# A change to a kernel

A Trainium2 kernel in raw Bass. Each change is traced through the code before it is run; then its result is given, and at the end why.

## The inputs

From the reference program:

~~~python
D_MODEL = 1024
BATCH = 1
SEQ = 1024
DEPTH = 1
DEC_BATCH = 1
DEC_SEQ = 64
PAST_LEN = 128
CHUNK = 64
SB_HEADS = 8
SB_HEAD_DIM = 128
SB_WIDTH = SB_HEADS * SB_HEAD_DIM
Q_BLOCK = 128
HG_HEADS = 8
HG_KEY_DIM = 128
HG_VAL_DIM = 128
HG_KEY_WIDTH = HG_HEADS * HG_KEY_DIM
HG_VAL_WIDTH = HG_HEADS * HG_VAL_DIM
HG_BLOCK = CHUNK // 4
LB_FLOOR = 1e-30
N_EXPERTS = 64
TOP_K = 8
N_GROUPS = 8
TOPK_GROUPS = 4
D_EXPERT = 256
D_SHARED = 256
ROUTE_SCALE = 2.5
EXPERT_BLOCK = 128
NEG_BIG = -1e9
ALPHA = (2 * DEPTH) ** 0.25
BETA = (8 * DEPTH) ** -0.25
LN_EPS = 1e-5
RMS_EPS = 1e-6
IN_SPLITS = (SB_WIDTH, SB_WIDTH, SB_WIDTH, HG_KEY_WIDTH, HG_KEY_WIDTH, HG_VAL_WIDTH, HG_VAL_WIDTH, D_MODEL, D_MODEL)
IN_WIDTH = sum(IN_SPLITS)
kernel_name = "stickbreak_hgrn2_moe_deepnorm_stream"
F32 = jnp.float32
_drawn_inputs = setup_inputs
def setup_inputs(seed: int = 0) -> dict:
    key = jax.random.key(seed)
    ks = jax.random.split(key, 24)
    def nrm(k, shape, scale):
        return jax.random.normal(k, shape, F32) * scale
    col_scale = jnp.asarray(np.concatenate(
        [np.full((s,), BETA if i in (2, 5) else 1.0, np.float32) for i, s in enumerate(IN_SPLITS)]))
    return {
        "x_prompt": nrm(ks[0], (BATCH, SEQ, D_MODEL), 1.0),
        "x_sample": nrm(ks[1], (DEC_BATCH, DEC_SEQ, D_MODEL), 1.0),
        "cache_sb_k": nrm(ks[2], (DEPTH, DEC_BATCH, PAST_LEN, SB_HEADS, SB_HEAD_DIM), 1.0),
        "cache_sb_v": nrm(ks[3], (DEPTH, DEC_BATCH, PAST_LEN, SB_HEADS, SB_HEAD_DIM), BETA),
        "state_hgrn": nrm(ks[4], (DEPTH, DEC_BATCH, HG_HEADS, HG_KEY_DIM, HG_VAL_DIM), 0.5),
        "ln_in_g": 1.0 + nrm(ks[5], (D_MODEL,), 0.02),
        "ln_in_b": nrm(ks[6], (D_MODEL,), 0.02),
        "w_in": nrm(ks[7], (DEPTH, D_MODEL, IN_WIDTH), D_MODEL ** -0.5) * col_scale,
        "w_out": nrm(ks[8], (DEPTH, SB_WIDTH, D_MODEL), SB_WIDTH ** -0.5 * BETA),
        "hg_norm": 1.0 + nrm(ks[9], (DEPTH, HG_VAL_DIM), 0.02),
        "hg_lb_logits": nrm(ks[10], (DEPTH, HG_KEY_WIDTH), 0.1),
        "ln1_g": 1.0 + nrm(ks[11], (DEPTH, D_MODEL), 0.02),
        "ln1_b": nrm(ks[12], (DEPTH, D_MODEL), 0.02),
        "w_router": nrm(ks[13], (DEPTH, D_MODEL, N_EXPERTS), D_MODEL ** -0.5),
        "router_bias": nrm(ks[14], (DEPTH, N_EXPERTS), 0.01),
        "w_exp_gate": nrm(ks[15], (DEPTH, N_EXPERTS, D_MODEL, D_EXPERT), D_MODEL ** -0.5),
        "w_exp_up": nrm(ks[16], (DEPTH, N_EXPERTS, D_MODEL, D_EXPERT), D_MODEL ** -0.5),
        "w_exp_down": nrm(ks[17], (DEPTH, N_EXPERTS, D_EXPERT, D_MODEL), D_EXPERT ** -0.5 * BETA),
        "w_sh_gate": nrm(ks[18], (DEPTH, D_MODEL, D_SHARED), D_MODEL ** -0.5),
        "w_sh_up": nrm(ks[19], (DEPTH, D_MODEL, D_SHARED), D_MODEL ** -0.5),
        "w_sh_down": nrm(ks[20], (DEPTH, D_SHARED, D_MODEL), D_SHARED ** -0.5 * BETA),
        "ln2_g": 1.0 + nrm(ks[21], (DEPTH, D_MODEL), 0.02),
        "ln2_b": nrm(ks[22], (DEPTH, D_MODEL), 0.02),
    }
def setup_inputs(seed=0):
    import zlib
    import numpy as np
    out = dict(_drawn_inputs(seed))
    spreads = {}
    factors = {'cache_sb_k': 3.578, 'state_hgrn': 8.0, 'hg_norm': 3.02, 'ln2_g': 2.749, 'ln2_b': 2.828}
    for name, (base, spread) in spreads.items():
        noise = np.random.default_rng([zlib.crc32(name.encode()), seed]).standard_normal(out[name].shape)
        drawn = base * np.exp(spread * noise) if base else spread * noise
        out[name] = __import__('jax').numpy.asarray(drawn.astype(out[name].dtype))
    for name, factor in factors.items():
        out[name] = (out[name] * factor).astype(out[name].dtype)
    return out
~~~

## The kernel

This version passes the check below. Parts that the changes do not touch are left out, as marked.

~~~python
from contextlib import ExitStack
import concourse.bass as bass
import numpy as np
from concourse import mybir
F32 = mybir.dt.float32
I32 = mybir.dt.int32
U32 = mybir.dt.uint32
F32R = mybir.dt.float32r
ACT = mybir.ActivationFunctionType
ALU = mybir.AluOpType
AX = mybir.AxisListType
P = 128
# ... lines 13 to 16 left out
NT = (T + P - 1) // P
HEADS = 8
HH = 4
# ... lines 20 to 36 left out
LEVELS = [1, 2, 4, 8, 16, 32, 64]
NL = len(LEVELS)
CHUNKS = [(0, 368), (368, 368), (736, 352)]
# ... lines 40 to 52 left out
class Phase:
    def __init__(self, nc, names, software_dma=()):
        self.nc, self.stack = nc, ExitStack()
        self.sems = [self.stack.enter_context(nc.semaphore(n)) for n in names.split()]
        self.queued = [self.sems[names.split().index(n)] for n in software_dma]
    def __enter__(self):
        self.block_ctx = self.nc.Block()
        return self.block_ctx.__enter__(), self.sems
    def __exit__(self, *a):
        self.block_ctx.__exit__(*a)
        self.nc.all_engine_barrier()
        for s in self.queued:
            self.nc.gpsimd.dma_reset(range(s.num, s.num + 1))
            self.nc.gpsimd.sem_clear(s)
        for s in self.sems:
            self.nc.sync.sem_clear(s)
        self.nc.all_engine_barrier()
        self.stack.close()
# ... lines 71 to 87 left out
def build(nc, a, o):
    ctx = ExitStack()
    with ctx:
        def sb(name, shape, dt=F32):
            return ctx.enter_context(nc.sbuf_tensor(name, shape, dt))
# ... lines 93 to 99 left out
        ps = ctx.enter_context(nc.psum_tensor("ps", [P, 8, 512], F32))
# ... lines 101 to 103 left out
        before = sb("before", [P, P])
# ... lines 105 to 111 left out
        with ExitStack() as mix_ctx:
# ... lines 113 to 117 left out
            masks = msb("masks", [P, NL + 1, P])
            lbc = msb("lbc", [P, 3, HEADS])
            mixer_constants(nc, a, tri, masks, lbc)
            with nc.Fori(0, HALVES) as half:
                with ExitStack() as c2:
# ... lines 123 to 128 left out
                    with nc.sbuf_tensor("levels", [P, NL + 2, T], F32) as levels:
# ... lines 130 to 136 left out
def constants(nc, ident, ones, before):
    with Phase(nc, "set_up") as (block, (set_up,)):
# ... lines 139 to 149 left out
def mixer_constants(nc, a, tri, masks, lbc):
    with Phase(nc, "memo pooled loaded dve act") as (block, (memo, pooled, loaded, dve_s, act_s)):
# ... lines 152 to 180 left out
        def _(pool):
# ... lines 182 to 192 left out
            for i, h in enumerate(LEVELS):
# ... lines 194 to 199 left out
def input_norm(nc, a, xn_d, ps, ident, xT, st):
    with ExitStack() as c:
# ... lines 202 to 204 left out
        with Phase(nc, "par_in x_in0 x_in1 dve_s var_ready root_ready y_ready t_done t_high t_low stored0 stored1") as (block, (
# ... lines 206 to 278 left out
def load_group(sp, a, w, half, cols, g):
    src = a["w_in"][0].rearrange("(k p) n -> p k n", p=P)[:, :, bass.ds(half * W512 + cols[g // 2] + g % 2 * GW, GW)]
# ... lines 281 to 299 left out
class Steps:
    def __init__(self, forms):
        self.list = []
        self.last = []
        for g, f in enumerate(x for form in forms for x in (form, form)):
# ... lines 305 to 315 left out
def project_step(pe, w, xT, ps, bank, g, f, i):
    for k in range(KT):
        if f == "T":
            c0, cw = CHUNKS[i[1]]
            e = i[0] * P - g % 2 * GW
            out, cols, toks = ps[:, bank, 0:cw], slice(e, e + P), slice(c0, c0 + cw)
# ... lines 322 to 328 left out
def products(pe, steps, w, xT, ps, banks, split, mm_done, read_done, lo=0):
    seen = set()
    for n, (g, f, i) in enumerate(steps.list):
# ... lines 332 to 338 left out
def project_qkv(nc, a, o, half, w, xT, ps, ident, qT, kT, v, room):
# ... lines 340 to 342 left out
    with ExitStack() as c:
        krow = room[:, :, :].rearrange("p h t -> p (h t)")[:, 0:2 * W512].rearrange("p (b n) -> p b n", b=2)
        with Phase(nc, "arrived rounded split mm_done act_read dve_read k_done k_copied v_out kout0 kout1") as (block, (
# ... lines 346 to 348 left out
            def _(sp):
                load_groups(sp, a, w, half, cols, arrived, split, 0, 6)
                hs = bass.ds(half * HH, HH)
# ... lines 352 to 380 left out
            def copy_out(eng, copy, me):
                for n, (g, f, i) in enumerate(steps.list):
# ... lines 383 to 385 left out
                    if f == "T":
                        c0, cw = CHUNKS[i[1]]
                        dst = (qT, kT)[g // 2][:, i[0], c0:c0 + cw]
# ... lines 389 to 418 left out
def attention(nc, a, half, w, ps, ident, tri, qT, kT, v, room, osb_d):
# ... lines 420 to 422 left out
    for s in range(2):
        for n, i in enumerate([u[1] for u in units if u[0] == s and u[4]]):
# ... lines 425 to 430 left out
    with ExitStack() as c:
        def sb(name, shape):
            return c.enter_context(nc.sbuf_tensor(name, shape, F32))
# ... lines 434 to 438 left out
        Z, C, O, X = (0, 1), (2, 3), (4, 5), 6
        with Phase(nc, "cache_in ct_done ct_copied z_done z_copied abs_done e_done l_done sp_done sp_masked c_done "
                       "arg_done w_done w_masked c_next o_done o_copied out0 out1 dve_s arrived rounded split") as (block, (
                cache_in, ct_done, ct_copied, z_done, z_copied, abs_done, e_done, l_done, sp_done, sp_masked, c_done,
                arg_done, w_done, w_masked, c_next, o_done, o_copied, out0, out1, dve_s, arrived, rounded, split)):
            outs = (out0, out1)
            diag = [n for n, u in enumerate(units) if u[3]]
            finals = [n for n, u in enumerate(units) if u[4]]
# ... lines 447 to 452 left out
            def _(sp):
                hs = bass.ds(half * HH, HH)
# ... lines 455 to 457 left out
                for n, f in enumerate(finals):
                    s, i = units[f][:2]
                    m = rows(i)
                    sp.wait_ge(o_copied, n + 1)
                    sp.dma_start(osb_d[bass.ds(half, 1), i * P:i * P + m, :].rearrange("a p n -> (a p) n"),
# ... lines 463 to 466 left out
            def _(pe):
# ... lines 468 to 504 left out
                def values(n):
# ... lines 506 to 508 left out
                    if u[3]:
                        pe.wait_ge(w_masked, diag.index(n) + 1)
                        k = tiles[u[0], u[1]]
                        if k:
                            f = [x for x in finals if x < n and units[x][0] == u[0]]
                            pe.wait_ge(o_copied, finals.index(f[-1]) + 1)
                    for h in range(HH):
                        vals = cv[:, h * P:(h + 1) * P] if u[2] < 0 else v[:kr, u[2], h * P:(h + 1) * P]
                        mm = pe.matmul(ps[:m, O[u[0]], h * P:(h + 1) * P], arg[:kr, n % 2, h * m:(h + 1) * m], vals,
                                       start=u[3] and h == 0, stop=u[4], skip_group_check=True)
                    mm.then_inc(o_done, 1)
# ... lines 520 to 530 left out
            def _(act):
# ... lines 532 to 534 left out
                def front(n):
                    u = units[n]
                    m, kr = shape(u)
                    w_ = HH * m
# ... lines 539 to 541 left out
                    act.activation(z[:kr, n % 2, 0:w_], ps[:kr, Z[n % 2], 0:w_], ACT.Copy, scale=SCALE).then_inc(z_copied, 1)
# ... lines 543 to 545 left out
                    act.activation(sp_[:kr, n % 2, 0:w_], sp_[:kr, n % 2, 0:w_], ACT.Exp, scale=-1.0).then_inc(e_done, 1)
                    act.wait_ge(e_done, n + 1)
                    act.activation(sp_[:kr, n % 2, 0:w_], sp_[:kr, n % 2, 0:w_], ACT.Ln, bias=1.0).then_inc(l_done, 1)
                def back(n):
                    u = units[n]
                    m, kr = shape(u)
                    w_ = HH * m
                    act.wait_ge(arg_done, n + 1)
                    act.activation(arg[:kr, n % 2, 0:w_], arg[:kr, n % 2, 0:w_], ACT.Exp).then_inc(w_done, 1)
# ... lines 555 to 560 left out
            def _(dve):
                ch = Chain(dve, dve_s)
                def front(n):
                    u = units[n]
                    m, kr = shape(u)
                    w_ = HH * m
# ... lines 567 to 569 left out
                    absolute(dve, sp_[:kr, n % 2, 0:w_], z[:kr, n % 2, 0:w_]).then_inc(abs_done, 1)
                def middle(n):
                    u = units[n]
                    m, kr = shape(u)
                    w_ = HH * m
                    dve.wait_ge(l_done, n + 1)
                    dve.scalar_tensor_tensor(out=sp_[:kr, n % 2, 0:w_], in0=z[:kr, n % 2, 0:w_], scalar=0.0,
                                             in1=sp_[:kr, n % 2, 0:w_], op0=ALU.max, op1=ALU.add).then_inc(sp_done, 1)
                def back(n):
                    u = units[n]
                    m, kr = shape(u)
                    w_ = HH * m
                    dve.wait_ge(c_done, n + 1)
                    if n >= 2:
                        dve.wait_ge(o_done, n - 1)
                    if u[3]:
                        ch(dve.tensor_tensor(arg[:kr, n % 2, 0:w_], z[:kr, n % 2, 0:w_], ps[:kr, C[u[0]], 0:w_], ALU.subtract))
                        dve.tensor_scalar(arg[:kr, n % 2, 0:w_], arg[:kr, n % 2, 0:w_], 0.0, None, ALU.min).then_inc(arg_done, 1)
                    else:
                        dve.tensor_tensor(arg[:kr, n % 2, 0:w_], z[:kr, n % 2, 0:w_], ps[:kr, C[u[0]], 0:w_],
                                          ALU.subtract).then_inc(arg_done, 1)
                def outputs(n):
# ... lines 592 to 595 left out
                    dve.wait_ge(o_done, n + 1)
                    if k >= 2:
                        dve.wait_ge(outs[k % 2], 16 * (k // 2))
                    dve.tensor_copy(ob[:m, k % 2, :], ps[:m, O[units[n][0]], :]).then_inc(o_copied, 1)
# ... lines 600 to 608 left out
            def _(pool):
                for k, n in enumerate(diag):
# ... lines 611 to 620 left out
                    w_ = view(arg[:kr, n % 2, :], m)
                    pool.tensor_tensor(w_, w_, below, ALU.mult).then_inc(w_masked, 1)
def project_hgrn(nc, a, half, w, xT, ps, lbc, qT, kT, bT, v):
    steps = Steps("TTR")
    BANKS = 8
    with ExitStack() as c:
# ... lines 627 to 629 left out
        with Phase(nc, "arrived rounded split mm_done act_read dve_s act_s") as (block, (
                arrived, rounded, split, mm_done, act_read, dve_s, act_s)):
            NS = len(steps.list)
            TURNS = 11
            SETUP = 2
            @block.sync
            def _(sp):
                load_groups(sp, a, w, half, HGRN_COLS, arrived, split, AHEAD, 6)
            @block.gpsimd
            def _(pool):
                steps.split(pool, w, arrived, rounded, split, mm_done, AHEAD, AHEAD)
            @block.tensor
            def _(pe):
                products(pe, steps, w, xT, ps, BANKS, split, mm_done, (act_read,), AHEAD)
            @block.scalar
            def _(act):
                n = 0
                def copy_out(lo, hi):
                    for n in range(lo, hi):
                        g, f, i = steps.list[n]
                        act.wait_ge(mm_done, n + 1)
                        if f == "T":
                            c0, cw = CHUNKS[i[1]]
                            act.activation((bT, qT)[g // 2][:, i[0], c0:c0 + cw], ps[:, n % BANKS, 0:cw],
                                           (ACT.Copy, ACT.Silu)[g // 2]).then_inc(act_read, 1)
                        else:
                            m = rows(i)
                            act.activation(v[:m, i, group_columns(g)], ps[:m, n % BANKS, 0:GW], ACT.Copy).then_inc(act_read, 1)
                def turn(*args, **kw):
                    nonlocal n
                    act.activation(*args, **kw).then_inc(act_s, 1)
                    n += 1
                    act.wait_ge(act_s, n)
                copied = 3
                copy_out(0, copied)
                for h in range(HH):
                    base = SETUP + TURNS * h
                    act.wait_ge(dve_s, base + 2)
                    turn(tmp[:, :], tmp[:, :], ACT.Exp, scale=-1.0)
                    turn(tmp[:, :], tmp[:, :], ACT.Ln, bias=1.0)
                    act.wait_ge(dve_s, base + 4)
                    turn(kT[:, h, :], kT[:, h, :], ACT.Exp)
                    act.wait_ge(dve_s, base + 7)
                    turn(tmp[:, :], tmp[:, :], ACT.Exp, scale=-1.0)
                    turn(tmp[:, :], tmp[:, :], ACT.Ln, bias=1.0)
                    copy_out(copied, copied + 7)
                    copied += 7
                copy_out(copied, NS)
            @block.vector
            def _(dve):
                ch = Chain(dve, dve_s)
                ch(dve.memset(keep[:, :], 1.0))
                ch(dve.memset(keep[:, 0:T:P], 0.0))
                for h in range(HH):
                    A = bT[:, h, :]
                    NLb = lbc[:, 2, bass.ds(half * HH + h, 1)]
                    om = lbc[:, 1, bass.ds(half * HH + h, 1)]
                    na = 5 * h
                    dve.wait_ge(act_read, 3 * h + 3)
                    ch(absolute(dve, tmp[:, :], A))
                    ch(dve.tensor_scalar(kT[:, h, :], A, 0.0, None, ALU.min))
                    dve.wait_ge(act_s, na + 2)
                    ch(dve.tensor_tensor(tmp[:, :], kT[:, h, :], tmp[:, :], ALU.subtract))
                    ch(dve.tensor_tensor(kT[:, h, :], tmp[:, :], A, ALU.subtract))
                    ch(dve.tensor_scalar(A, A, NLb, None, ALU.add))
                    ch(dve.scalar_tensor_tensor(out=low[:, :], in0=A, scalar=0.0, in1=tmp[:, :], op0=ALU.min,
                                                op1=ALU.subtract))
                    ch(absolute(dve, tmp[:, :], A))
                    dve.wait_ge(act_s, na + 5)
                    ch(dve.tensor_tensor(tmp[:, :], tmp[:, :], low[:, :], ALU.subtract))
                    ch(dve.tensor_scalar(tmp[:, :], tmp[:, :], 0.0, None, ALU.min))
                    ch(dve.tensor_tensor_scan(A, keep[:, :], tmp[:, :], 0.0, ALU.mult, ALU.add))
                    ch(dve.tensor_scalar(kT[:, h, :], kT[:, h, :], om, None, ALU.mult))
def hgrn(nc, a, o, half, ps, ident, masks, x, qT, kT, bT, v, ohg_d):
    PARTS = [(0, 512), (512, T - 512)]
    parts = [(h, *p) for h in range(HH) for p in PARTS]
    chunks = []
    for n, (h, c0, cw) in enumerate(parts):
        for c in range(c0, c0 + cw, P):
            chunks.append((n, h, c, min(P, T - c), c // P))
    NC = len(chunks)
# ... lines 711 to 716 stand in the diff
        pm = sb("pm", [P, 2, NL + 1, P])
        aT = sb("aT", [P, 2, P])
# ... lines 719 to 731 stand in the diff
                return 3 if k[4] == NT - 1 else (k[4] + 1) % 2
            def halves(n):
                h, c0, cw = parts[n]
                out = []
                for i, hw in enumerate(LEVELS):
                    w_ = cw // (2 * hw) * (2 * hw)
                    for side in range(2):
                        out.append((i, side, hw, c0, w_))
                return out
            def seg(ap, c0, w_, hw, side):
                return ap[:, c0:c0 + w_].rearrange("p (g u) -> p g u", u=2 * hw)[:, :, side * hw:side * hw + hw]
            def ends(c0, cw):
                out = [(c0, cw // P * P, P)]
# ... lines 745 to 757 stand in the diff
                    base = n * (NL + 2)
                    for i, side, hw, b0, w_ in halves(n):
                        if side == 0:
                            pool.wait_ge(exp_done, base + i + 1)
                        q = (kT, qT)[side][:, h, :]
                        xs = seg(x[:, i, :], b0, w_, hw, side)
                        pool.tensor_tensor(xs, xs, seg(q, b0, w_, hw, side), ALU.mult).then_inc(x_done, 1)
                    for i, q in ((NL, qT), (NL + 1, kT)):
                        pool.wait_ge(exp_done, base + i + 1)
                        xs = x[:, i, c0:c0 + cw]
                        pool.tensor_tensor(xs, xs, q[:, h, c0:c0 + cw], ALU.mult).then_inc(x_done, 1)
            @block.scalar
            def _(act):
                for h in range(HH):
                    act.activation(eb[:, h, 0:NT - 1], bT[:, h, P - 1:SEQ:P], ACT.Exp).then_inc(eb_done, 1)
                    act.activation(eb[:, h, NT - 1:NT], bT[:, h, T - 1:T], ACT.Exp).then_inc(eb_done, 1)
# ... lines 774 to 779 stand in the diff
                def copies(j):
                    k = chunks[j]
                    m = k[3]
                    act.wait_ge(ke_done, j + 1)
                    if j >= 2:
                        act.wait_ge(su_done, j - 1)
                    act.activation(ke[:m, j % 2, :], ps[:m, KE, 0:P], ACT.Copy).then_inc(ke_copied, 1)
                    act.wait_ge(o_done, j + 1)
                    if j >= 2:
                        act.wait_ge(o_out[j % 2], 16 * (j // 2))
                    act.activation(orow[:m, j % 2, :], ps[:m, O[j % 2], 0:P], ACT.Copy).then_inc(o_copied, 1)
# ... lines 791 to 809 stand in the diff
            def _(dve):
                def diffs(n):
                    h, c0, cw = parts[n]
                    b = bT[:, h, :]
                    if n >= 2:
# ... lines 815 to 821 stand in the diff
                        dve.tensor_tensor(xs, *((mid, bs) if side == 0 else (bs, mid)), ALU.subtract).then_inc(diff_done, 1)
                    dve.tensor_copy(x[:, NL, c0:c0 + cw], b[:, c0:c0 + cw]).then_inc(diff_done, 2)
                    es = ends(c0, cw)
                    for e0, ew, u in es:
                        g = ew // u
                        bs = b[:, e0:e0 + ew].rearrange("p (g u) -> p g u", u=u)
                        xs = x[:, NL + 1, e0:e0 + ew].rearrange("p (g u) -> p g u", u=u)
                        dve.tensor_tensor(xs, bs[:, :, u - 1:u].to_broadcast([P, g, u]), bs, ALU.subtract) \
                            .then_inc(diff_done, 2 // len(es))
                def scores(j):
                    n, h, c0, m, t = chunks[j]
                    s = NL + 1 if m == P else NL
                    dve.wait_ge(p_done, j + 1)
                    if j >= 2:
                        dve.wait_ge(a_done, j - 1)
                    pp = ps[:m, 2 * (j % 2):2 * (j % 2) + 2, :].rearrange("p b (l t) -> p (b l) t", l=4)[:, 0:s, 0:m]
                    dve.tensor_tensor(pm[:m, j % 2, 0:s, 0:m], pp, masks[:m, 0:s, 0:m], ALU.mult).then_inc(masked, 1)
                    dve.wait_ge(masked, j + 1)
                    if j >= 2:
                        dve.wait_ge(o_done, j - 1)
                    dve.tensor_reduce(aT[:m, j % 2, 0:m], pm[:m, j % 2, 0:s, 0:m].rearrange("p l t -> p t l"), AX.X,
                                      ALU.add).then_inc(a_done, 1)
                def state(j):
                    k = chunks[j]
                    dve.wait_ge(su_done, j + 1)
                    dve.wait_ge(o_done, max(j - 1, 1))
                    if j >= 1:
                        dve.wait_ge(s_done, j)
# ... lines 850 to 874 stand in the diff
                    n, h, c0, m, t = chunks[j]
                    if j == first_of[n]:
                        pe.wait_ge(x_done, PER * (n + 1))
                    if j >= 2:
                        pe.wait_ge(masked, j - 1)
                    b0 = 2 * (j % 2)
                    pe.matmul(ps[:m, b0, 0:m], kT[:, h, c0:c0 + m], qT[:, h, c0:c0 + m], start=True, stop=True)
                    for i in range(NL if m == P else NL - 1):
                        xs = x[:, i, c0:c0 + m]
                        mm = pe.matmul(ps[:m, b0 + (i + 1) // 4, (i + 1) % 4 * P:(i + 1) % 4 * P + m], xs, xs,
                                       start=True, stop=True)
                    mm.then_inc(p_done, 1)
                    if j >= 1:
                        pe.wait_ge(ke_copied, j)
                    pe.transpose(ps[:m, KE, 0:P], x[:, NL + 1, c0:c0 + m], ident[:, :]).then_inc(ke_done, 1)
                def outputs(j):
                    k = chunks[j]
                    n, h, c0, m, t = k
                    vals = v[:m, t, h * P:(h + 1) * P]
                    pe.wait_ge(a_done, j + 1)
                    if j >= 2:
                        pe.wait_ge(o_copied, j - 1)
                    pe.matmul(ps[:m, O[j % 2], 0:P], aT[:m, j % 2, 0:m], vals, start=True, stop=False)
# ... lines 898 to 907 stand in the diff
                        pe.wait_ge(s_done, j)
                    pe.matmul(ps[:, SU, 0:P], ke[:m, j % 2, :], vals, start=True, stop=True).then_inc(su_done, 1)
                products(0)
                for j in range(NC):
                    if j + 1 < NC and chunks[j + 1][0] == chunks[j][0]:
                        products(j + 1)
                        outputs(j)
                    else:
                        outputs(j)
                        if j + 1 < NC:
                            products(j + 1)
def merge(nc, a, half, w, xT, ps, ident, g1, osb_d, ohg_d, mT_d):
    cols = (C_HG, C_GH, C_GS)
    steps = Steps("RRR")
    BANKS = 6
    with ExitStack() as c:
        def sb(name, shape):
            return c.enter_context(nc.sbuf_tensor(name, shape, F32))
        og = sb("og", [P, NT, W512])
        oa = sb("oa", [P, NT, W512])
        s = sb("sg", [P, 2, GW])
        mT = sb("mT", [P, 2, HH, P])
        sq = sb("sq", [P, P])
        rs = sb("rs", [P, NT, 8])
        hn = sb("hn", [P, P])
        with Phase(nc, "arrived rounded split mm_done act_read loads squares var roots rstd s_done g0 g0n on prod m_done t_done t_copied m_out0 m_out1 dve_s") as (
                block, (arrived, rounded, split, mm_done, act_read, loads, squares, var, roots, rstd, s_done, g0, g0n, on, prod, m_done,
                        t_done, t_copied, m_out0, m_out1, dve_s)):
            m_out = (m_out0, m_out1)
            NH = 2 * NT
            HG = HH // 2
            @block.sync
            def _(sp):
                load_groups(sp, a, w, half, cols, arrived, split, 0, 1)
                sp.dma_start(hn[:, :], a["hg_norm"][0].partition_broadcast(P)).then_inc(loads, 16)
                for buf, d in ((og, ohg_d), (oa, osb_d)):
                    sp.dma_start(buf[:, 0:NT - 1, :], d[bass.ds(half, 1), 0:SEQ, :].rearrange("a (t p) n -> p (a t) n", p=P)).then_inc(loads, 16)
                    sp.dma_start(buf[:DEC, NT - 1, :], d[bass.ds(half, 1), SEQ:T, :].rearrange("a p n -> (a p) n")).then_inc(loads, 16)
                for g in range(1, 6):
                    sp.wait_ge(split, g)
                    load_group(sp, a, w, half, cols, g).then_inc(arrived, 16)
                for t in range(NT):
                    m = rows(t)
                    sp.wait_ge(t_copied, t + 1)
                    sp.dma_start(mT_d[:, bass.ds(half * HH, HH), t * P:t * P + m], mT[:, t % 2, :, 0:m]).then_inc(m_out[t % 2], 16)
                sp.wait_ge(m_out[0], 16 * 5)
                sp.wait_ge(m_out[1], 16 * 4)
                sp.wait_ge(loads, 80)
            def turn(pe, t):
                m = rows(t)
                pe.wait_ge(m_done, NT + t + 1)
                if t >= 2:
                    pe.wait_ge(t_copied, t - 1)
                for h in range(HH):
                    mm = pe.transpose(ps[:, BANKS + t % 2, h * P:h * P + m], g1[:m, t, h * P:(h + 1) * P], ident[:m, :m])
                mm.then_inc(t_done, 1)
            @block.tensor
            def _(pe):
                for n, (g, f, t) in enumerate(steps.list):
                    if t == 0:
                        pe.wait_ge(split, g + 1)
                    if n >= BANKS:
                        pe.wait_ge(s_done, n - BANKS + 1)
                        e = n - BANKS
                        if e < NH:
                            pe.wait_ge(g0, e + 1)
                    project_step(pe, w, xT, ps, n % BANKS, g, f, t).then_inc(mm_done, 1)
                    if g == 5 and t >= 2:
                        turn(pe, t - 2)
                for t in (NT - 2, NT - 1):
                    turn(pe, t)
            @block.scalar
            def _(act):
                first_high(act, w, arrived, rounded)
                act.wait_ge(loads, 80)
                for t in range(NT):
                    m = rows(t)
                    for h in range(HH):
                        act.activation(sq[:m, :], og[:m, t, h * P:(h + 1) * P], ACT.Square,
                                       accum_out=rs[:m, t, h:h + 1]).then_inc(squares, 1)
# ... lines 988 to 999 left out
                for n, (g, f, t) in enumerate(steps.list):
# ... lines 1001 to 1010 left out
                    act.activation(s[:m, n % 2, :], ps[:m, n % BANKS, 0:GW], ACT.Sigmoid).then_inc(s_done, 1)
# ... lines 1012 to 1016 left out
            def _(dve):
# ... lines 1018 to 1027 left out
                for n, (g, f, t) in enumerate(steps.list):
# ... lines 1029 to 1031 left out
                    dve.wait_ge(s_done, n + 1)
# ... lines 1033 to 1059 left out
def output_projection(nc, a, ps, ident, gcol, bcol, st, mT_d, xT, xn_d, h2_d):
    with ExitStack() as c:
# ... lines 1062 to 1067 left out
        with Phase(nc, "par_in wo_in0 wo_in1 w_high w_low m_in0 m_in1 m_high m_low x_in0 x_in1 mm_done sum_done dve_s var_ready root_ready y_ready t_done t_act stored0 stored1") as (block, (
# ... lines 1069 to 1163 left out
def router(nc, a, ps, xT, gates, chosen, picks):
    with ExitStack() as c:
        def sb(name, shape):
            return c.enter_context(nc.sbuf_tensor(name, shape, F32))
# ... lines 1168 to 1179 left out
        with Phase(nc, "r_in pooled memo mm_done s_done dve_s") as (block, (r_in, pooled, memo, mm_done, s_done, dve_s)):
# ... lines 1181 to 1192 left out
            def _(pe):
                pe.wait_ge(r_in, 32)
                for t in range(NT):
                    m = rows(t)
                    if t >= 2:
                        pe.wait_ge(s_done, t - 1)
# ... lines 1199 to 1203 left out
            def _(act):
                for t in range(NT):
# ... lines 1206 to 1209 left out
                    act.activation(s[:m, t % 2, :], ps[:m, t % 2, 0:NE], ACT.Sigmoid).then_inc(s_done, 1)
            @block.vector
            def _(dve):
# ... lines 1213 to 1215 left out
                for t in range(NT):
# ... lines 1217 to 1219 left out
                    dve.wait_ge(s_done, t + 1)
# ... lines 1221 to 1244 left out
def dispatch(nc, a, ps, ident, ones, before, xT, gates, chosen, picks, ys_d, dest, w8, tab, tok_d, plan_d,
# ... lines 1246 to 1248 left out
    with ExitStack() as c:
        def sb(name, shape, dt=F32):
            return c.enter_context(nc.sbuf_tensor(name, shape, dt))
# ... lines 1252 to 1275 left out
        with Phase(nc, "pooled filled w_in pos_done cnt_done dve_s slot_read dest_done sent plan_out tb_in tb_f tbT_done tab_s "
                       "gu_done s_done h_done d_done y_act y_dve yo0 yo1") as (block, (
                pooled, filled, w_in, pos_done, cnt_done, dve_s, slot_read, dest_done, sent, plan_out, tb_in, tb_f, tbT_done,
                tab_s, gu_done, s_done, h_done, d_done, y_act, y_dve, yo0, yo1)):
            y_out = (yo0, yo1)
            @block.gpsimd
            def _(pool):
# ... lines 1283 to 1288 left out
                for t in range(NT):
                    m = rows(t)
                    pool.wait_ge(dest_done, t + 1)
                    for k in range(TOPK):
                        pool.indirect_dma_start(out=tok_d[:, :], out_offset=bass.IndirectOffsetOnAxis(ap=dest[:m, t, k:k + 1], axis=0),
# ... lines 1294 to 1318 left out
            def _(dve):
# ... lines 1320 to 1367 left out
                for n, (f, ci) in enumerate(steps):
                    c0, cw = CHUNKS[ci]
                    dve.wait_ge(s_done, n + 1)
                    dve.tensor_tensor(hT[:, f, c0:c0 + cw], sl[:, n % 2, 0:cw], ps[:, 1, 0:cw], ALU.mult).then_inc(h_done, 1)
                for n, (t, b) in enumerate(dsteps):
# ... lines 1373 to 1385 left out
            def _(act):
                for n, (f, ci) in enumerate(steps):
                    c0, cw = CHUNKS[ci]
# ... lines 1389 to 1391 left out
                    act.activation(sl[:, n % 2, 0:cw], ps[:, 0, 0:cw], ACT.Silu).then_inc(s_done, 1)
                for n, (t, b) in enumerate(dsteps):
# ... lines 1394 to 1401 left out
            def _(pe):
# ... lines 1403 to 1415 left out
                for n, (f, ci) in enumerate(steps):
                    c0, cw = CHUNKS[ci]
                    if n:
                        pe.wait_ge(h_done, n)
                    for wt, bank in ((wg, 0), (wu, 1)):
                        for k in range(KT):
                            mm = pe.matmul(ps[:, bank, 0:cw], wt[:, k, f * P:(f + 1) * P], xT[:, k, c0:c0 + cw],
# ... lines 1423 to 1425 left out
                for n, (t, b) in enumerate(dsteps):
# ... lines 1427 to 1437 left out
def experts(nc, a, ps, ident, tab, h2_d, ye_d, bufs):
# ... lines 1439 to 1441 left out
    with ExitStack() as c:
        def sb(name, shape, dt=F32):
            return c.enter_context(nc.sbuf_tensor(name, shape, dt))
# ... lines 1445 to 1450 left out
        with Phase(nc, "cleared g_in0 g_in1 u_in0 u_in1 d_in0 d_in1 idx_ready x_in0 x_in1 t_done x_high x_low gh gl uh ul dh dl "
                       "g_done u_done s_done h_s h_high h_done d_done y_ready st0 st1") as (block, (
                cleared, gi0, gi1, ui0, ui1, di0, di1, idx_ready, xi0, xi1, t_done, x_high, x_low, gh, gl, uh, ul, dh, dl,
                g_done, u_done, s_done, h_s, h_high, h_done, d_done, y_ready, st0, st1)):
# ... lines 1455 to 1457 left out
            def source(n, e):
                return a[n][0, bass.ds(e, 1), :, :].rearrange("o (k p) n -> p (o k) n", p=P)
# ... lines 1460 to 1490 left out
            def _(sp):
# ... lines 1492 to 1494 left out
                def store(e, b):
                    sp.wait_ge(y_ready, 4 * e + 4)
                    sp.dma_start(ye_d[bass.ds(e * CAP, P), :], yo[:, b, 0, :]).then_inc(stored[b], 16)
                    sp.dma_start(ye_d[bass.ds(e * CAP + P, C2), :], yo[:C2, b, 1, :]).then_inc(stored[b], 16)
# ... lines 1499 to 1517 left out
            def _(pool):
# ... lines 1519 to 1522 left out
                def body(e, b, half):
# ... lines 1524 to 1526 left out
                    pool.tensor_copy(idx[:, b, 0:1], tab[:, bass.ds(e, 1), 0]).then_inc(idx_ready, 1)
                    pool.tensor_copy(idx[:C2, b, 1:2], tab[:C2, bass.ds(e, 1), 1]).then_inc(idx_ready, 1)
                    pool.wait_ge(idx_ready, 2)
                    pool.sem_clear(idx_ready)
                    for j, m in ((0, P), (1, C2)):
                        pool.indirect_dma_start(out=xg[:m, b, j, :], out_offset=None, in_=h2_d[:, :],
                                                in_offset=bass.IndirectOffsetOnAxis(ap=idx[:m, b, j:j + 1], axis=0),
# ... lines 1534 to 1579 left out
            def _(act):
# ... lines 1581 to 1595 left out
                def body(e, b, half):
# ... lines 1597 to 1603 left out
                    act.activation(sl[:, :], ps[:, GB, 0:2 * CAP], ACT.Silu).then_inc(s_done, 1)
# ... lines 1605 to 1613 left out
            def _(dve):
                def x_low_part(e):
                    for n, ((dst, src), (hi, _)) in enumerate(zip(transposed(xl), transposed(xh))):
# ... lines 1617 to 1621 left out
                def body(e, b, half):
# ... lines 1623 to 1626 left out
                    dve.wait_ge(s_done, e + 1)
# ... lines 1628 to 1640 left out
def overflow(nc, a, ps, ident, h2_d, ys_d, tok_d, plan_d, gates_d, only_d, bufs):
    wg, wu, wd, xg, sl, yo = bufs
    with ExitStack() as c:
        idx = c.enter_context(nc.sbuf_tensor("oidx", [P, 1], U32))
        gr, on, pr = (c.enter_context(nc.sbuf_tensor(n, [P, NE], F32)) for n in ("ogr", "oon", "opr"))
# ... lines 1646 to 1650 left out
        with nc.Fori(0, OVB) as i:
            with nc.If(i < total):
                with Phase(nc, "oin ocl ox ot ocp ogu os oh od osc oy oout", ("ox", "oout")) as (block, (
# ... lines 1654 to 1656 left out
                    def _(sp):
                        sp.dma_start(idx[:, :], tok_d[bass.ds(first, P), :]).then_inc(oin, 16)
                        e = sp.value_load(plan_d[bass.ds(i, 1), 0:1], min_val=0, max_val=NE - 1)
                        for dst, n in ((wg, "w_exp_gate"), (wu, "w_exp_up"), (wd, "w_exp_down")):
                            sp.dma_start(dst[:, 0, :, :], a[n][0, bass.ds(e, 1), :, :].rearrange("o (k p) n -> p (o k) n", p=P)) \
                                .then_inc(oin, 16)
                        sp.dma_start(on[:, :], only_d[bass.ds(i, 1), :].rearrange("o e -> (o e)").partition_broadcast(P)).then_inc(oin, 16)
                    @block.gpsimd
                    def _(pool):
# ... lines 1666 to 1669 left out
                        at = bass.IndirectOffsetOnAxis(ap=idx[:, :], axis=0)
# ... lines 1671 to 1720 left out
def combine(nc, a, o, gcol, bcol, st, ys_d, dest, w8, ye_d, h2_d):
    RING = 8
    with ExitStack() as c:
# ... lines 1724 to 1727 left out
        with Phase(nc, " ".join(ring) + " cleared used par_in x_in0 x_in1 dve_s var_ready root_ready y_ready yo0 yo1 yo2") as (block, sems):
# ... lines 1729 to 1745 left out
            def _(pool):
# ... lines 1747 to 1749 left out
                for n in range(NT * TOPK):
# ... lines 1751 to 1754 left out
                    pool.indirect_dma_start(out=row[:m, n % RING, :], out_offset=None, in_=ye_d[:, :],
                                            in_offset=bass.IndirectOffsetOnAxis(ap=dest[:m, t, k:k + 1], axis=0),
# ... lines 1757 to 1788 left out
        def sb(name, shape, dt=F32):
            return c.enter_context(nc.sbuf_tensor(name, shape, dt))
# ... lines 1791 to 1807 left out
_INS = ["x_prompt", "x_sample", "cache_sb_k", "cache_sb_v", "state_hgrn", "ln_in_g", "ln_in_b", "w_in", "w_out", "hg_norm",
# ... lines 1809 to 1812 left out
def kernel(**inputs):
# ... lines 1814 to 1821 left out
    outs = [nc.dram_tensor(f"out_{i}", s, F32, kind="ExternalOutput").ap() for i, s in enumerate(_OUTS)]
# ... lines 1823 to 1825 left out
~~~

## The check

Each version is built for the chip and then run in the instruction-level simulator with its race detector on. The run must end, and the outputs must be finite and agree with the reference within bounds. A version can fail by a data race, a semaphore race, a deadlock, NaN or inf, wrong values, a read of memory that it has not written, or a refusal by the build. The simulator fills memory that was never written with NaN and refuses most reads of bytes that still belong to an earlier tile. The race detector takes semaphore waits and drains, with what follows from them, as order. Queue order serves between TensorE's matmuls and transposes, except in the row-tile case below; on another engine it does not order a compute instruction's write after an earlier compute instruction's read, whatever the distance. It also counts as data races, when nothing orders them, two engines on one PSUM bank and 32-partition quadrant, reads included; two matmuls from different row tiles of one tiling mode into one bank and quadrant; and two Pool instructions in which different Q7 cores both read or both write the same 16 partitions, the cores being counted from each operand's start partition. A wait on an engine's compute instruction covers its earlier compute instructions. Most reads of SBUF or PSUM bytes last written under another tensor's name are refused, padding included.

## Change 1, to the kernel above

~~~diff
--- before.py
+++ after.py
@@ -711,6 +711,7 @@
     last_of = {n: max(i for i, k in enumerate(chunks) if k[0] == n) for n in range(len(parts))}
     first_of = {n: min(i for i, k in enumerate(chunks) if k[0] == n) for n in range(len(parts))}
     PER = 2 * NL + 2
+    LOT = 4
     with ExitStack() as c:
         def sb(name, shape):
             return c.enter_context(nc.sbuf_tensor(name, shape, F32))
@@ -719,13 +720,13 @@
         ke = sb("ke", [P, 2, P])
         orow = sb("orow", [P, 2, P])
         eb = sb("eb", [P, HH, NT])
-        S = sb("S", [P, 4, P])
+        S = sb("S", [P, 2, 4, P])
         O, KE, SU = (4, 5), 6, 7
-        with Phase(nc, "zeroed s_in diff_done exp_done eb_done x_done p_done masked a_done o_done o_copied o_out0 o_out1 "
-                       "ke_done ke_copied su_done s_done s_out") as (block, (
-                zeroed, s_in, diff_done, exp_done, eb_done, x_done, p_done, masked, a_done, o_done, o_copied, o_out0, o_out1,
-                ke_done, ke_copied, su_done, s_done, s_out)):
-            o_out = (o_out0, o_out1)
+        with Phase(nc, "zeroed s_in0 s_in1 diff_done exp_done eb_done x_done p_done masked a_done o_done o_copied o_out0 o_out1 "
+                       "ke_done ke_copied su_done s_done s_out0 s_out1") as (block, (
+                zeroed, s_in0, s_in1, diff_done, exp_done, eb_done, x_done, p_done, masked, a_done, o_done, o_copied, o_out0, o_out1,
+                ke_done, ke_copied, su_done, s_done, s_out0, s_out1)):
+            o_out, s_in, s_out = (o_out0, o_out1), (s_in0, s_in1), (s_out0, s_out1)
             def src_state(k):
                 return 2 if k[4] == NT - 1 else k[4] % 2
             def dst_state(k):
@@ -745,13 +746,26 @@
                 if cw % P:
                     out.append((c0 + cw // P * P, cw % P, cw % P))
                 return out
+            def put_states(sp, h):
+                hd = bass.ds(half * HH + h, 1)
+                sp.dma_start(o[4][0, 0, hd, :, :].rearrange("a c v -> (a c) v"), S[:, h % 2, 0, :]).then_inc(s_out[h % 2], 16)
+                sp.dma_start(o[7][0, 0, hd, :, :].rearrange("a c v -> (a c) v"), S[:, h % 2, 3, :]).then_inc(s_out[h % 2], 16)
             @block.sync
             def _(sp):
-                for h in range(HH):
-                    if h >= 1:
-                        sp.wait_ge(s_done, NT * h)
-                    sp.dma_start(S[:, 2, :], a["state_hgrn"][0, 0, bass.ds(half * HH + h, 1), :, :]
-                                 .rearrange("a c v -> (a c) v")).then_inc(s_in, 16)
+                for h in range(HH + 1):
+                    if h >= 2:
+                        sp.wait_ge(s_done, NT * (h - 1))
+                        put_states(sp, h - 2)
+                    if h == HH:
+                        break
+                    if h >= 2:
+                        sp.wait_ge(s_out[h % 2], 32 * (h // 2))
+                    sp.dma_start(S[:, h % 2, 2, :], a["state_hgrn"][0, 0, bass.ds(half * HH + h, 1), :, :]
+                                 .rearrange("a c v -> (a c) v")).then_inc(s_in[h % 2], 16)
+                sp.wait_ge(s_done, NT * HH)
+                put_states(sp, HH - 1)
+                for b in range(2):
+                    sp.wait_ge(s_out[b], 16 * HH)
             @block.gpsimd
             def _(pool):
                 for n, (h, c0, cw) in enumerate(parts):
@@ -774,6 +788,8 @@
                 def exps(n):
                     h, c0, cw = parts[n]
                     for i in range(NL + 2):
+                        if i == LOT:
+                            yield
                         w_ = cw // (2 * LEVELS[i]) * (2 * LEVELS[i]) if i < NL else cw
                         act.wait_ge(diff_done, 2 * (NL + 2) * n + 2 * (i + 1))
                         act.activation(x[:, i, c0:c0 + w_], x[:, i, c0:c0 + w_], ACT.Exp).then_inc(exp_done, 1)
@@ -791,19 +807,15 @@
                     act.wait_ge(o_copied, j + 1)
                     act.dma_start(ohg_d[bass.ds(half, 1), k[4] * P:k[4] * P + m, k[1] * P:(k[1] + 1) * P]
                                   .rearrange("a p n -> (a p) n"), orow[:m, j % 2, :]).then_inc(o_out[j % 2], 16)
-                exps(0)
-                for n in range(len(parts)):
-                    if n + 1 < len(parts):
-                        exps(n + 1)
-                    for j in range(first_of[n], last_of[n] + 1):
-                        copies(j)
-                    if n % 2:
-                        h = parts[n][0]
-                        act.wait_ge(s_done, NT * (h + 1))
-                        hd = bass.ds(half * HH + h, 1)
-                        act.dma_start(o[4][0, 0, hd, :, :].rearrange("a c v -> (a c) v"), S[:, 0, :]).then_inc(s_out, 16)
-                        act.dma_start(o[7][0, 0, hd, :, :].rearrange("a c v -> (a c) v"), S[:, 3, :]).then_inc(s_out, 16)
-                act.wait_ge(s_out, 32 * HH)
+                for _ in exps(0):
+                    pass
+                coming = iter(())
+                for j in range(NC):
+                    copies(j)
+                    n = chunks[j][0]
+                    if j == first_of[n] and n + 1 < len(parts):
+                        coming = exps(n + 1)
+                    next(coming, None)
                 act.wait_ge(o_out0, 16 * (NC // 2))
                 act.wait_ge(o_out1, 16 * (NC // 2))
             @block.vector
@@ -815,7 +827,9 @@
                         dve.wait_ge(o_done, last_of[n - 2] + 1)
                         dve.wait_ge(ke_done, last_of[n - 2] + 1)
                         dve.wait_ge(p_done, last_of[n - 2] + 1)
-                    for i, side, hw, b0, w_ in halves(n):
+                    for k, (i, side, hw, b0, w_) in enumerate(halves(n)):
+                        if k == 2 * LOT:
+                            yield
                         mid = b[:, b0:b0 + w_].rearrange("p (g u) -> p g u", u=2 * hw)[:, :, hw - 1:hw] \
                             .to_broadcast([P, w_ // (2 * hw), hw])
                         bs, xs = seg(b, b0, w_, hw, side), seg(x[:, i, :], b0, w_, hw, side)
@@ -850,25 +864,27 @@
                     if k[4] == 0:
                         dve.wait_ge(eb_done, 2 * HH)
                     if k[4] == NT - 1:
-                        dve.wait_ge(s_in, 16 * (k[1] + 1))
-                    dve.scalar_tensor_tensor(out=S[:, dst_state(k), :], in0=S[:, src_state(k), :],
+                        dve.wait_ge(s_in[k[1] % 2], 16 * (k[1] // 2 + 1))
+                    dve.scalar_tensor_tensor(out=S[:, k[1] % 2, dst_state(k), :], in0=S[:, k[1] % 2, src_state(k), :],
                                              scalar=eb[:, k[1], k[4]:k[4] + 1], in1=ps[:, SU, 0:P], op0=ALU.mult,
                                              op1=ALU.add).then_inc(s_done, 1)
-                diffs(0)
-                diffs(1)
+                for _ in diffs(0):
+                    pass
                 scores(0)
+                coming = iter(())
                 for j in range(NC):
                     if j + 1 < NC:
-                        n = chunks[j + 1][0]
-                        if j + 1 == first_of[n] and n + 1 < len(parts):
-                            diffs(n + 1)
                         scores(j + 1)
                     if chunks[j][4] == 0:
-                        if chunks[j][1]:
-                            dve.wait_ge(s_out, 32 * chunks[j][1])
-                        dve.memset(S[:, 0, :], 0.0).then_inc(zeroed, 1)
+                        if chunks[j][1] >= 2:
+                            dve.wait_ge(s_out[chunks[j][1] % 2], 32 * (chunks[j][1] // 2))
+                        dve.memset(S[:, chunks[j][1] % 2, 0, :], 0.0).then_inc(zeroed, 1)
                         dve.wait_ge(zeroed, chunks[j][1] + 1)
                     state(j)
+                    n = chunks[j][0]
+                    if j == first_of[n] and n + 1 < len(parts):
+                        coming = diffs(n + 1)
+                    next(coming, None)
             @block.tensor
             def _(pe):
                 def products(j):
@@ -898,10 +914,10 @@
                     if t == 0:
                         pe.wait_ge(zeroed, h + 1)
                     if t == NT - 1:
-                        pe.wait_ge(s_in, 16 * (h + 1))
+                        pe.wait_ge(s_in[h % 2], 16 * (h // 2 + 1))
                     elif j >= 1:
                         pe.wait_ge(s_done, j)
-                    pe.matmul(ps[:m, O[j % 2], 0:P], x[:, NL, c0:c0 + m], S[:, src_state(k), :], start=False,
+                    pe.matmul(ps[:m, O[j % 2], 0:P], x[:, NL, c0:c0 + m], S[:, h % 2, src_state(k), :], start=False,
                               stop=True).then_inc(o_done, 1)
                     pe.wait_ge(ke_copied, j + 1)
                     if j >= 1:
~~~

### Trace

1. The hunks, in order.
 - `LOT = 4` is a split point for level loops.
 - `S` grows from `[P, 4, P]` to `[P, 2, 4, P]`, a slot per head parity. `s_in` and `s_out` become pairs of semaphores.
 - `put_states` stores `S[:, h % 2, 0, :]` and `S[:, h % 2, 3, :]` to `o[4]` and `o[7]`. The sync queue runs it, and the loads go to `S[:, h % 2, 2, :]`.
 - `exps` becomes a generator yielding at `i == LOT`.
 - The scalar loop drops its state stores, its `s_done` wait and its `s_out` wait, and drives `exps` from the chunk loop.
 - `diffs` becomes a generator yielding at `k == 2 * LOT`.
 - `state`, the memset and the vector loop use the new slots. `diffs(n + 1)` now starts after `state(first_of[n])`.
 - The PE waits on `s_in[h % 2]` and reads `S[:, h % 2, ...]`.

2. Shapes. The `NT = 9` tiles cover T = 1088, and HH = 4. Parts are (0,512) with 4 chunks and (512,576) with 5, so there are 8 parts and NC = 36. First chunks are 0, 4, 9, 13, 18, 22, 27, 31. The Phase string and its tuple both hold 20 names in the same order. `S` adds 2 KiB per partition; the total cannot be formed from the printed lines, and the growth is small.

3. Do the generators issue everything? `halves(n)` gives 14 entries, so k = 8 (level 4, side 0) is reached and the generator yields once. `diffs(0)` is drained by its `for`. At j = 0, `coming = diffs(1)` and `next` issues levels 0 to 3. At j = 1 `next` issues levels 4 to 6, the copy and the `ends` rows, and finishes. Later calls return None. For the shortest part, 4 chunks, the second trip comes at the second chunk, leaving two spare. The last start is n = 6: `diffs(7)` at j = 27 and 28. At n = 7 the test `n + 1 < len(parts)` stops it. `exps` yields at i = 4 of 9 and runs on the same trips. Nothing is left unissued.

4. Counts. One part of `diffs` increments `diff_done` by 14 + 2 + 2 = 18, and `exps` waits for `2 * (NL + 2) * n + 2 * (i + 1)`, 18n + 2(i+1). After the first half of part 1 the count is 18 + 8 = 26, exactly what i = 3 of `exps(1)` needs. The single-engine order is unchanged, so the split leaves each threshold with its meaning.

5. Could the later start of `diffs` deadlock? Take the boundary n = 0 to 1. PE: `outputs(3)`, then `products(4)`, which needs `x_done` 32. That needs pool part 1, then `exps(1)`, issued by ACT after `copies(0)` and `copies(1)`, then `diffs(1)`, issued by DVE after `state(0)` and `state(1)`.
 - `state(1)` needs `su_done` 2, thus `outputs(1)`, which needs `a_done` 2 from `scores(1)`, issued before `state(0)`.
 - `scores(2)`, ahead of `state(1)`, needs `p_done` 3. `products(2)` precedes `outputs(1)` on PE and waits for `masked` 1 and `ke_copied` 2; the latter is the first half of `copies(1)`, which follows only the first half of `exps(1)`. That half needs DVE work after `state(0)`, already free.
 - `scores(4)` stands at j = 3, after all of `diffs(1)`.
 No cycle appears. At n = 1 the start moves to j = 4, and `diffs(2)` waits for `o_done`, `ke_done` and `p_done` of 4; `state(4)` has already waited for `su_done` 5, so these are met.

6. Does `diffs(n + 1)` overwrite live bytes of x? It shares columns with part n-1. Its three waits cover the PE readers of that part; pool reads end before `x_done`, which the PE waited for, and ACT reads end before the pool's. The order is closed by `dve.wait_ge(p_done, last_of[n - 2] + 1)` and its two companions. `exps` then follows through `diff_done`.

7. The sync engine by hand. h = 0 and 1: loads into slots 0 and 1. h = 2: wait `s_done` 9, put head 0, wait `s_out[0]` 32, load head 2. h = 3: wait 18, put head 1, wait `s_out[1]` 32, load head 3. h = 4: wait 27, put head 2, break. Then wait 36, put head 3, and wait 64 on each `s_out`. Each receives two heads of two DMAs, 64, so `16 * HH` is right and all stores land before the phase clears.

8. Are the final states in rows 0 and 3? At t = 7 `dst_state` gives 8 % 2 = 0; at t = 8 it gives 3. The ninth `s_done` of the head is t = 8, and it covers the earlier vector writes. The stores read finished bytes.

9. Can head 2 overwrite slot 0 too early? Its memset waits `s_out[0]` for 32, both stores of head 0. PE reads of the slot precede `su_done` 9, which `state(8)` waited for. The load into row 2 follows `s_done` 9, which covers the vector read of row 2 and, through `su_done`, the PE read. Head 1 needs no such wait: slot 1 has no earlier reader in this phase, and the preceding phase ended at a barrier. Row 0 is read only after the memset; row 1 is written at t = 0 before t = 1 reads it; row 2 is awaited by PE and DVE.

10. Semaphore races. The Trainium skill's DMA page warns that two DMAs in flight on one semaphore can fill an intermediate count. Here `s_out[0]` at 32 is the full total of the two DMAs issued. The next increments come after `s_done` 27, which follows the DVE wait at j = 18; the sync engine also waited itself. For `s_out[1]`, head 3's stores follow `s_done` 36, after the DVE wait at j = 27. For `s_in[0]`, head 2's load follows `s_done` 9, itself after the PE and DVE waits for 16. No foreign increment can meet those waits.

11. Do the waits removed from ACT matter? The old `act.wait_ge(s_done, ...)` guarded only its own stores, now guarded on sync. ACT touches no `S`. `orow` keeps `o_out`, and the final waits 16 * 18 match 36 chunks.

12. PSUM. Banks 0-3 keep `p_done` and `masked`; O keeps `o_copied`; KE keeps `ke_copied`; SU keeps `su_done` and `s_done`. Moved diffs and exps touch SBUF only. Does the PE still wait before reading a changed state? For t = 0 of head 1, `zeroed` 2 and `s_done` 9; both hold.

13. Weighing. Arithmetic and per-engine operand forms are unchanged. The riskiest new access is the reuse of slot 0 by head 2, closed by `dve.wait_ge(s_out[chunks[j][1] % 2], 32 * (chunks[j][1] // 2))` and, for the load, the sync engine's `s_done` and `s_out` waits. No fault was found; the remaining doubt is the unseen space total. The forecast is a pass.

Verdict before the run: it passes the check (chance of passing: 92 in 100).

### Result

The version passed the check.

## Why change 1 passed

A near version failed with a semaphore race:

~~~text
SemaphoreRace: PE (I-6502) waits for semaphore $160 s_in >= 16, which can be met by SP (I-4990) (incremented it to 16) and also by SP (I-4997) (incremented it to 32): on hardware the wait may pass after either.
~~~

From that version to this one (the hunks that bear on the fault; 2 others are left out):

~~~diff
--- before.py
+++ after.py
@@ -723,9 +723,9 @@
         S = sb("S", [P, 2, 4, P])
         O, KE, SU = (4, 5), 6, 7
-        with Phase(nc, "zeroed s_in diff_done exp_done eb_done x_done p_done masked a_done o_done o_copied o_out0 o_out1 "
-                       "ke_done ke_copied su_done s_done s_out") as (block, (
-                zeroed, s_in, diff_done, exp_done, eb_done, x_done, p_done, masked, a_done, o_done, o_copied, o_out0, o_out1,
-                ke_done, ke_copied, su_done, s_done, s_out)):
-            o_out = (o_out0, o_out1)
+        with Phase(nc, "zeroed s_in0 s_in1 diff_done exp_done eb_done x_done p_done masked a_done o_done o_copied o_out0 o_out1 "
+                       "ke_done ke_copied su_done s_done s_out0 s_out1") as (block, (
+                zeroed, s_in0, s_in1, diff_done, exp_done, eb_done, x_done, p_done, masked, a_done, o_done, o_copied, o_out0, o_out1,
+                ke_done, ke_copied, su_done, s_done, s_out0, s_out1)):
+            o_out, s_in, s_out = (o_out0, o_out1), (s_in0, s_in1), (s_out0, s_out1)
             def src_state(k):
                 return 2 if k[4] == NT - 1 else k[4] % 2
@@ -760,10 +760,11 @@
                         break
                     if h >= 2:
-                        sp.wait_ge(s_out, 32 * (h - 1))
+                        sp.wait_ge(s_out[h % 2], 32 * (h // 2))
                     sp.dma_start(S[:, h % 2, 2, :], a["state_hgrn"][0, 0, bass.ds(half * HH + h, 1), :, :]
-                                 .rearrange("a c v -> (a c) v")).then_inc(s_in, 16)
+                                 .rearrange("a c v -> (a c) v")).then_inc(s_in[h % 2], 16)
                 sp.wait_ge(s_done, NT * HH)
                 put_states(sp, HH - 1)
-                sp.wait_ge(s_out, 32 * HH)
+                for b in range(2):
+                    sp.wait_ge(s_out[b], 16 * HH)
             @block.gpsimd
             def _(pool):
@@ -864,5 +865,5 @@
                         dve.wait_ge(eb_done, 2 * HH)
                     if k[4] == NT - 1:
-                        dve.wait_ge(s_in, 16 * (k[1] + 1))
+                        dve.wait_ge(s_in[k[1] % 2], 16 * (k[1] // 2 + 1))
                     dve.scalar_tensor_tensor(out=S[:, k[1] % 2, dst_state(k), :], in0=S[:, k[1] % 2, src_state(k), :],
                                              scalar=eb[:, k[1], k[4]:k[4] + 1], in1=ps[:, SU, 0:P], op0=ALU.mult,
@@ -914,5 +915,5 @@
                         pe.wait_ge(zeroed, h + 1)
                     if t == NT - 1:
-                        pe.wait_ge(s_in, 16 * (h + 1))
+                        pe.wait_ge(s_in[h % 2], 16 * (h // 2 + 1))
                     elif j >= 1:
                         pe.wait_ge(s_done, j)
~~~

The easiest break was the prefetch. `if h >= 2` lets sync issue the state loads of heads 0 and 1 with no wait between them, so both can be in flight. In the near version both did `.then_inc(s_in, 16)`. Its message shows PE's wait for `s_in >= 16` being satisfiable by I-4990 (to 16) or I-4997 (to 32); the likely lines are `pe.wait_ge(s_in, 16 * (h + 1))` and the two loads.

The rule that decides it comes from the message: a wait may not be satisfiable by different unordered increments. The Trainium skill's DMA page gives the hardware reason: a later DMA's early engine completions can fill an earlier DMA's count.

This version gives each parity its own semaphore, `.then_inc(s_in[h % 2], 16)`, awaited by `s_in[h % 2], 16 * (h // 2 + 1)` on PE and the matching wait on DVE. Head 1 no longer touches head 0's count. Head 2's load follows `s_done` 9, which comes after PE's and DVE's waits for 16; head 3's follows `s_done` 18 likewise. Before the change one shared `s_in` was safe, because each load after the first waited for `s_done` of `NT * h`.

The `s_out` counts are likewise ordered: head 2's stores follow `s_done` 27, after DVE's wait at j = 18. The simulator pass does not settle chip behaviour; neither version's chip run is shown.

The trace in hindsight. The forecast was right. Step 10 decided it: it tied the second increments of `s_in[0]` and of both `s_out` semaphores to `s_done` counts that follow the earlier waits, the order that the near version's shared `s_in` lacked. It did not name `s_in[1]`, where head 3's load follows `s_done` 18 in the same way. Step 4 has one false phrase, "The single-engine order is unchanged": on the vector engine `diffs(1)` formerly ran before `scores(0)`, and now starts after `state(0)`. The order among the `diff_done` increments is kept, and 18 per part and 26 for `exps(1)` at i = 3 recount correctly. Step 5 took up the moved order and closed the deadlock question. The pass settles the open doubt about total space. The left-out lines carried no other step.

To carry over. When a change prefetches a second load, check whether two DMAs can now be in flight on one semaphore, and that each slot's next increment is ordered after every wait on its previous count, or after the increments that such a wait counted.
